# A change to a kernel

A Trainium2 kernel in raw Bass. Each change is traced through the code before it is run; then its result is given, and at the end why.

## The inputs

From the reference program:

~~~python
D_MODEL = 2048
BATCH = 1
SEQ = 256
DEPTH = 1
N_Q_HEADS = 16
N_KV_HEADS = 4
Q_GROUP = N_Q_HEADS // N_KV_HEADS
HEAD_DIM = 128
WINDOW = 128
BLOCK = 128
ATTN_WIDTH = N_Q_HEADS * HEAD_DIM
KV_WIDTH = N_KV_HEADS * HEAD_DIM
SSM_WIDTH = D_MODEL // 2
SSM_GROUP = 16
SSM_GROUPS = SSM_WIDTH // SSM_GROUP
SSM_STATE = 64
DT_MIN = 1e-3
DT_MAX = 1e-1
PEER_HEADS = 8
N_KEYS = 128
N_EXPERTS = N_KEYS * N_KEYS
PEER_QDIM = 256
PEER_HALF = PEER_QDIM // 2
PEER_TOPK = 16
PEER_TOKEN_BLOCK = 128
RMS_EPS = 1e-6
IN_WIDTH = ATTN_WIDTH + 2 * KV_WIDTH + SSM_WIDTH + 2 * D_MODEL
IN_SPLITS = (ATTN_WIDTH, ATTN_WIDTH + KV_WIDTH, ATTN_WIDTH + 2 * KV_WIDTH,
             ATTN_WIDTH + 2 * KV_WIDTH + SSM_WIDTH,
             ATTN_WIDTH + 2 * KV_WIDTH + SSM_WIDTH + D_MODEL)
DEPTH_2 = 2
GRID_W = 64
CTX_LEN = 256
Q_BLOCK = 128
ROPE_THETA = 10000.0
EPS = 1e-6
ALPHA = (2 * DEPTH_2) ** 0.25
BETA = (8 * DEPTH_2) ** -0.25
N_EVEN = (DEPTH_2 + 1) // 2
N_ODD = DEPTH_2 // 2
def setup_inputs(seed=0):
    out = dict(first_inputs(seed))
    for name, value in second_inputs(seed + 1).items():
        if name != "x":
            out[name + "_2"] = value
    return out
def setup_inputs(seed=0):
    import zlib
    import numpy as np
    out = dict(_drawn_inputs(seed))
    spreads = {}
    factors = {'mix_norm_g': 4.524,
     'q_norm_g': 8.0,
     'k_norm_g': 8.0,
     'attn_sink': 5.251,
     'ssm_a_re': 8.0,
     'ssm_b_re': 3.213,
     'ssm_b_im': 3.174,
     'ssm_c_re': 3.206,
     'ssm_c_im': 3.2,
     'ffn_norm_g': 3.051,
     'ctx_2': 8.0,
     'c_ctx_2': 4.546,
     'b_mod_2': 8.0,
     'a_q_norm_2': 8.0,
     'a_w_qb_2': 8.0,
     'a_kv_norm_2': 8.0,
     'a_w_kvb_2': 4.862,
     'c_w_in_2': 3.08,
     'c_q_norm_2': 8.0,
     'c_k_norm_2': 8.0,
     'c_w_out_2': 2.977}
    for name, (base, spread) in spreads.items():
        noise = np.random.default_rng([zlib.crc32(name.encode()), seed]).standard_normal(out[name].shape)
        drawn = base * np.exp(spread * noise) if base else spread * noise
        out[name] = __import__('jax').numpy.asarray(drawn.astype(out[name].dtype))
    for name, factor in factors.items():
        out[name] = (out[name] * factor).astype(out[name].dtype)
    return out
~~~

## The kernel

This version passes the check below. Parts that the changes do not touch are left out, as marked.

~~~python
from contextlib import ExitStack
import concourse.bass as bass
from concourse import mybir
import numpy as np
F32 = mybir.dt.float32
F32R = mybir.dt.float32r
U32 = mybir.dt.uint32
ALU = mybir.AluOpType
ACT = mybir.ActivationFunctionType
AX = mybir.AxisListType.X
P = 128
T = 256
D = 2048
KC = D // P
# ... lines 15 to 22 left out
ALPHA = float(4 ** 0.25)
# ... lines 24 to 37 left out
G0, N0, A0 = {}, {}, {}
# ... lines 39 to 58 left out
NVEC = (_v + 7) // 8 * 8
# ... lines 60 to 68 left out
class Tile:
    def __init__(self, phase, j, i=None, per=0, dper=None, acc=1, skip=0):
        self.i, self.gs = i, per
        self.ns = per if dper is None else dper
        g0 = G0[phase] + j + skip
        self.slot, self.g0 = g0 % RING, g0
        pat = MIXED.get(phase, [True])
        jd = sum(pat[t % len(pat)] for t in range(j + skip))
        self.n0 = N0[phase] + jd
        self.par = self.n0 % 2
        self.a0 = A0[phase] + (4 * jd if phase.startswith("mla") else jd)
    def loaded(self):
        return at(16 * (self.g0 // RING + 1), self.i, 16 * self.gs // RING)
    def done(self):
        return at(self.g0 + 1, self.i, self.gs)
    def bank(self):
        return self.a0 % 4
    def bank_free(self):
        return at(self.a0 // 4 + 1, self.i, self.ns // 4)
    def next(self):
        t = Tile.__new__(Tile)
        t.i, t.gs, t.ns, t.n0 = self.i, self.gs, self.ns, self.n0 + 1
        t.g0 = DENSE_AT[t.n0] if t.n0 < NDENSE else None
        t.slot = t.g0 % RING if t.g0 is not None else None
        t.par = t.n0 % 2
        return t
class Sig:
    def __init__(self, eng, sem):
        self.eng, self.sem, self.n, self.i, self.per, self.start = eng, sem, 0, None, 0, 0
    def inc(self, ins):
        ins.then_inc(self.sem, 1)
        self.n += 1
        return ins
    def now(self):
        return at(self.n, self.i, self.per)
    def link(self, ins):
        self.inc(ins)
        self.eng.wait_ge(self.sem, self.now())
class Loop:
# ... lines 108 to 115 left out
    def __exit__(self, *a):
        if a[0] is None:
            for s, per in self.sigs.items():
                assert s.n - s.start == per, (s.sem, s.n - s.start, per)
                s.n, s.i = s.start + per * self.times, None
        return self.f.__exit__(*a)
def build(nc, stream, vecs, consts, x_in, ctx_in, ssm_b, ssm_c, subkeys, out):
    es = ExitStack()
    with es:
# ... lines 125 to 127 left out
        def place(name, shape, dt, off):
            n = int(np.prod(shape[1:])) * 4
            assert base + off + n <= top, (name, off + n, top - base)
            mem[name] = nc.alloc_sbuf_tensor_at(name, shape, dt, offset=base + off)
            return mem[name]
        K = 1024
# ... lines 134 to 140 left out
        mods = place("mods", [P, 2, 48, 2], F32, o + 1792)
        Dd = (base + o + 1792 + 768 + 191) // 256 * 256 + 64 - base
# ... lines 143 to 157 left out
        cs = small[:, 32:64].rearrange("p (k s) -> p k s", s=2)
# ... lines 159 to 203 left out
        N2 = 2 * T
        xc = place("xc", [P, KC, T], F32, Dd + 16 * K)
        h2_hi = place("h2_hi", [P, KC, N2], F32R, Dd + 32 * K)
        h2_lo = place("h2_lo", [P, KC, N2], F32R, Dd + 64 * K)
        hm = place("hm", [P, KC, N2], F32, Dd + 96 * K)
        mx = place("mx", [P, KC, N2], F32, Dd + 96 * K)
        XX = place("XX", [P, KC, N2], F32, Dd)
# ... lines 211 to 213 left out
        lsq = place("lsq", [P, 2, N2], F32, CT)
        lrt = place("lrt", [P, 2, N2], F32, CT + 4 * K)
        cvc = place("cvc", [P, N2], F32, CT + 8 * K)
        cvu = place("cvu", [P, 2, T + 8], F32, CT + 10 * K)
        cva = place("cva", [P, N2], F32, CT)
        cvg = place("cvg", [P, N2], F32, CT + 2 * K)
        lh = place("lh", [P, 8, N2], F32R, Dd + 32 * K)
        ll = place("ll", [P, 8, N2], F32R, Dd + 48 * K)
        qn = place("qn", [P, 4, N2], F32, Dd + 64 * K)
        kn = place("kn", [P, 4, N2], F32, Dd + 72 * K)
        vn = place("vn", [P, 4, N2], F32, Dd + 80 * K)
        mrt = place("mrt", [P, 2, N2], F32, Dd + 88 * K)
        mst = place("mst", [P, 2, 16], F32, Dd + 92 * K)
# ... lines 227 to 235 stand in the diff
        csp = place("csp", [P, KC, 32], F32, Dd)
        mtmp = place("mtmp", [P, 512], F32, Dd + 2 * K)
        modf = mods[:].rearrange("p l m s -> p (l m s)")
        x_save = nc.dram_tensor("x_save", [P, KC, T], F32).ap()
        g_out = nc.dram_tensor("g_out", [8, P, 32, 64], F32).ap()
        def xt(a, n=1):
            return XX[:, a:a + n, T:N2]
# ... lines 243 to 247 left out
        def md(layer, part, k, seq):
            return mods[:, layer, 16 * part + k, seq:seq + 1]
        def mdd(layer, part, k, seq):
            return mods[:, layer, bass.ds(k + 16 * part, 1), seq]
        def V(name, c=0, n=1):
            a = VEC[name][0] + c
            return vec[:, a:a + n]
        def Vd(name, c):
            return vec[:, bass.ds(c + VEC[name][0], 1)]
        def C(name, a=0, b=None):
            s, n = CONST[name]
            return cst[:, s + a:s + (n if b is None else b)]
        banks = es.enter_context(nc.psum_tensor("banks", [P, 8, 512], F32))
        def bank(b, n=512, a=0):
            return banks[:, b, a:a + n]
        sems = {}
        def S(name):
            if name not in sems:
                sems[name] = es.enter_context(nc.semaphore(name))
            return sems[name]
# ... lines 268 to 270 left out
        acc_free = [S(f"acc_free{b}") for b in range(4)]
        HALF = BLK // 2
        def hi_split(act, t):
            if t.g0 is None:
                return
            act.wait_ge(tile_loaded[t.slot], t.loaded())
            if t.n0 >= 2:
                act.wait_ge(mm_done, at(DENSE_AT[t.n0 - 2] + 1, t.i, t.gs))
            for h in range(2):
                s = slice(h * HALF, (h + 1) * HALF)
                act.copy(w_hi[:, t.par, s], ring[:, t.slot, s]).then_inc(hi_done, 1)
        def lo_split(eng, t, h):
# ... lines 283 to 286 left out
            eng.tensor_tensor(w_lo[:, t.par, s], ring[:, t.slot, s], w_hi[:, t.par, s].bitcast(F32),
                              ALU.subtract).then_inc(lo_done[h], 1)
# ... lines 289 to 291 left out
        def dense(pe, t, xh, xl, n=T, b=None, before={}):
            if b is None:
                b = t.bank()
                pe.wait_ge(acc_free[b], t.bank_free())
            pe.wait_ge(lo_done[1], at(t.n0 + 1, t.i, t.ns))
            for k in range(BLK):
                if k in before:
                    before[k]()
                if k == HALF:
                    pe.wait_ge(lo_done[0], at(t.n0 + 1, t.i, t.ns))
                for w, x in ((w_hi, xh), (w_lo, xh), (w_hi, xl)):
                    m = pe.matmul(bank(b, n), w[:, t.par, k], x(k), start=(k == 0 and w is w_hi and x is xh),
                                  stop=(k == BLK - 1 and x is xl))
            m.then_inc(mm_done, 1)
# ... lines 306 to 311 left out
        def dense_slot(c0, v):
            return Tile("mix", MIX * c0 + mix_at(v, 0))
        def gate_banks(n):
            b = 2 * (n % 4)
            return banks[:, b:b + 2, :].rearrange("p b (t r) -> p (b t) r", r=P)
        def of_group(n, i, s):
# ... lines 318 to 323 stand in the diff
            for q in range(2):
                sp.dma_start(X[:, 8 * q:8 * q + 8], x_in[:, 8 * q:8 * q + 8]).then_inc(S(f"x_in{q}"), 16)
            for r in range(RING):
                sp.dma_start(ring[:, r], stream[r]).then_inc(tile_loaded[r], 16)
            with sp.Fori(1, NTILES // RING, 1) as i:
                for r in range(RING):
                    sp.wait_ge(mm_done, (i - 1) * RING + (r + 1))
                    sp.dma_start(ring[:, r], stream[i * RING + r]).then_inc(tile_loaded[r], 16)
# ... lines 332 to 337 stand in the diff
            act.dma_start(vec[:], vecs).then_inc(S("in_ready"), 16)
            act.dma_start(cst[:, 0:2 * P], consts[:, 0:2 * P]).then_inc(S("in_ready"), 16)
            act.dma_start(cst[:, 2 * P:], consts[:, 2 * P:]).then_inc(S("cst_in"), 16)
            def norm_square(r, q, n, dst):
                act.activation(dst, X[:, q:q + n], ACT.Square).then_inc(S("sq_ready"), 1)
            def norm_root(r, n):
                act.wait_ge(S("sum_done"), n + 4 * r)
                act.activation(rs[:, 0], bank(6, T), ACT.Sqrt, bias=V("eps"), scale=1.0 / D)\
                    .then_inc(S("root"), 1)
            def sqrt_table():
                act.activation(small[:, 8:9], V("eps"), ACT.Sqrt)
            act.wait_ge(S("in_ready"), 32)
            sqrt_table()
# ... lines 351 to 358 left out
            def split_hi(src, dst, ready, done, n=4, w=4, b0=0):
                for q in range(n):
                    if ready is not None:
                        act.wait_ge(ready, q + 1 + b0)
                    act.copy(dst[:, w * q:w * q + w], src[:, w * q:w * q + w]).then_inc(done, 1)
# ... lines 364 to 367 left out
            def tables(c0):
                act.wait_ge(S("phs_ready"), c0 + 1)
                act.activation(tab[c0 % 2][:], ph[:, 0:2], ACT.Sin, scale=TURN).then_inc(S("tab_ready"), 1)
            for j in range(8):
                hi_split(act, Tile("u", j).next())
                if j == 0:
                    act.activation(cs[:], V("cvec", 0, 32).rearrange("p (k s) -> p k s", s=2), ACT.Silu)\
                        .then_inc(S("cs_ready"), 1)
                    act.activation(s5w[:, 0], V("ssm_ls", 0, 64), ACT.Exp).then_inc(S("s5_act"), 1)
                if j == 2:
                    act.wait_ge(S("s5_dve"), 1)
                    act.activation(s5_r, s5w[:, 1], ACT.Exp).then_inc(S("s5_act"), 1)
                    act.activation(s5w[:, 6:8], s5w[:, 4:6], ACT.Sin, scale=TURN).then_inc(S("s5_act"), 1)
# ... lines 381 to 384 left out
            def mod_out(b):
                act.wait_ge(mm_done, Tile("mix", MIX * (b // 3) + mix_at((1, 4, 7)[b % 3], 1)).done())
                act.copy(mtmp[:], bank(7)).then_inc(S("mod_out"), 1)
            def mod_back(b):
                act.wait_ge(S("mod_turned"), b + 1)
                act.copy(modf[:, 8 * b:8 * b + 8], bank(7, 8)).then_inc(S("mod_read"), 1)
# ... lines 391 to 399 left out
            def gelu(c0):
                act.wait_ge(S("y_ready"), c0 + 1)
# ... lines 402 to 431 left out
            act.dma_start(C("nd"), consts[:, _nd:_nd + 512]).then_inc(S("back"), 16)
            gelu(7)
            def squares(g):
# ... lines 435 to 437 left out
                act.activation(sq5[:, 1:5], qku[:, 4 * g:4 * g + 4], ACT.Square).then_inc(S("sq5_ready"), 1)
# ... lines 439 to 461 left out
            def o_hi(q):
                act.wait_ge(S("o_ready"), 4 * q + 4)
                act.copy(h_hi[:, 4 * q:4 * q + 4], qku[:, 4 * q:4 * q + 4]).then_inc(S("o_hi_done"), 1)
            for h in range(HEADS):
# ... lines 466 to 470 left out
                act.activation(st[:, 6:8], st[:, 2:4], ACT.Exp, bias=V("sink", h)).then_inc(S("exp_done"), 1)
                hi_split(act, t.next())
                act.wait_ge(S("ptr_done"), h + 1)
                act.copy(prt[:], bank(6)).then_inc(S("prt_ready"), 1)
# ... lines 475 to 486 left out
            for j in range(KC):
                hi_split(act, Tile("attno", j).next())
                act.wait_ge(S("merged_ready"), j + 1)
                act.copy(m_hi[:, j], gates[:, j]).then_inc(S("m_hi_done"), 1)
# ... lines 491 to 533 left out
            act.sem_inc(S("acts_done"), 1)
            def gates_low(n, i=None, s=0):
# ... lines 536 to 538 left out
                for t in range(8):
                    act.activation(g_lo[:, n % 2, t], oh1[:, n % 2, t].bitcast(F32), ACT.Copy,
                                   scale=gp[:, 1, tokens(n, i, s, t, 1)].bitcast(F32))
                act.activation(g_hi[:, n % 2, 7], oh1[:, n % 2, 7].bitcast(F32), ACT.Copy,
                               scale=gp[:, 0, tokens(n, i, s, 7, 1)].bitcast(F32)).then_inc(S("g_lo_ready"), 1)
# ... lines 544 to 572 left out
            act.dma_start(C("rm"), consts[:, CONST["rm"][0]:CONST["rm"][0] + 1024]).then_inc(S("back"), 16)
            act.dma_start(C("rg"), consts[:, CONST["rg"][0]:CONST["rg"][0] + 512]).then_inc(S("back"), 16)
# ... lines 575 to 593 left out
            def mixer_in_hi(n, seqs):
                for q in range(4):
                    act.wait_ge(S("hm_ready"), q + 1 + 4 * n)
                    act.copy(h2_hi[:, 4 * q:4 * q + 4], hm[:, 4 * q:4 * q + 4]).then_inc(S("hm_hi"), 1)
# ... lines 598 to 601 left out
            for k in range(8):
                if k >= 2:
                    act.wait_ge(S("lsum_done"), k - 1)
                act.activation(lsq[:, k % 2], lat[:, k], ACT.Square).then_inc(S("lsq_ready"), 1)
# ... lines 606 to 610 left out
            with act.Fori(0, 8, 1) as i:
# ... lines 612 to 616 left out
                act.copy(cvc[:], bank(tc.bank())).then_inc(S("cvc_ready"), 1)
# ... lines 618 to 627 left out
            for q in range(4):
                act.copy(lh[:, 2 * q:2 * q + 2], lat[:, 2 * q:2 * q + 2]).then_inc(S("lh_done"), 1)
            def m_exp(n):
# ... lines 631 to 637 left out
                for b in range(2):
                    m_ = act.activation(msc[:, 2, b * T:(b + 1) * T], bank(6, T, b * T), ACT.Exp,
                                        bias=mst[:, n % 2, 2 + b:3 + b], accum_out=mst[:, n % 2, 6 + b:7 + b])
                m_.then_inc(S("mexp_done"), 1)
            def mx_high(q):
                if q == 2:
                    act.wait_ge(S("mpv_read"), 4)
                act.copy(h2_hi[:, 4 * q:4 * q + 4], mx[:, 4 * q:4 * q + 4]).then_inc(S("mx_hi"), 1)
            for hh in range(2):
# ... lines 647 to 660 left out
                for n in range(4 * hh, 4 * hh + 4):
                    act.wait_ge(S("mtr_done"), n + 1)
                    for b in range(2):
                        act.copy(mpt[:, b], bank(b)).then_inc(S("mpt_act"), 1)
# ... lines 665 to 668 left out
            def act_out(name, layer, n):
                act.wait_ge(S("mixed"), 1 + layer)
                src = mx if layer == 0 else q1
                for q in range(0 if layer else 3, 4):
                    act.copy(h2_hi[:, 4 * q:4 * q + 4, 0:n], src[:, 4 * q:4 * q + 4]).then_inc(S("mx_hi"), 1)
                if layer == 0:
                    act.wait_ge(S("x_saved"), 16)
                    act.dma_start(XX[:, :, 0:T], x_save).then_inc(S("xx_loaded"), 16)
# ... lines 677 to 703 stand in the diff
                act.activation(xt(0, 2), k1[:, j].rearrange("p (a t) -> p a t", a=2), ACT.Square)\
                    .then_inc(S("ksq_ready"), 1)
                act.wait_ge(S("ksum_done"), j + 1)
                act.activation(xt(2, 2), bank(4).rearrange("p (a t) -> p a t", a=2), ACT.Sqrt, bias=V("eps"),
                               scale=1.0 / P).then_inc(S("kroot"), 1)
            for j in range(4):
                hi_split(act, Tile("k1", j).next())
            for j in range(4):
                hi_split(act, Tile("v1", j).next())
                k_head_act(j)
            def q_square(h):
# ... lines 715 to 718 left out
                act.activation(head_slot(h, SQ), bank(t.bank(), T), ACT.Square).then_inc(S("qsq_ready"), 1)
# ... lines 720 to 737 left out
            hi_split(act, Tile("attn1", 0).next())
            gate_silu(0)
            for h in range(HEADS):
                for b in range(2):
                    act.wait_ge(S("h1max_ready"), 2 * h + b + 1)
                    act.activation(xt(2 * b, 2), bank(4 + b).rearrange("p (a t) -> p a t", a=2), ACT.Exp,
                                   bias=st[:, b:b + 1], accum_out=st[:, 4 + b:5 + b]).then_inc(S("h1exp_done"), 1)
                if h + 1 < HEADS:
                    hi_split(act, Tile("attn1", h + 1).next())
                    gate_silu(h + 1)
# ... lines 748 to 756 stand in the diff
                for q in range(2):
                    c = slice(4 * q, 4 * q + 4)
                    pool.wait_ge(S("h_hi_done"), 4 * r + q + 1)
                    pool.tensor_tensor(h_lo[:, c], ht[:, c], h_hi[:, c].bitcast(F32), ALU.subtract)\
                        .then_inc(S("h_pool"), 1)
            lo_split(pool, Tile("u", 0), 0)
            norm_lo(0)
# ... lines 764 to 831 left out
            with pool.Fori(0, 8, 1) as i:
                for j in range(4):
                    lo_split(pool, Tile("conv", j, i, 4).next(), 0)
            with pool.Fori(0, 2, 1) as i:
                for j in range(4):
                    lo_split(pool, Tile("agate", j, i, 4).next(), 0)
            for hh in range(2):
                for j in range(4 - hh):
                    lo_split(pool, Tile(f"mla{hh}", j).next(), 0)
# ... lines 841 to 846 stand in the diff
                with pool.Fori(0, cnt, 1) as i:
                    for j in range(4):
                        lo_split(pool, Tile(ph_, j, i, 4).next(), 0)
            for j in range(4):
                lo_split(pool, Tile("cout", 12 + j).next(), 0)
        @block.vector
        def _(dve):
            chain = Sig(dve, S("dve_chain"))
            for b in range(4):
                dve.sem_inc(acc_free[b], 1)
            dve.wait_ge(S("in_ready"), 32)
            chain.link(dve.tensor_scalar(small[:, 0:1], V("qg"), float(P) ** -0.5, None, ALU.mult))
            chain.link(dve.tensor_scalar(small[:, 9:10], V("cqn"), float(P) ** -0.5, None, ALU.mult))
# ... lines 860 to 863 left out
            def decay():
# ... lines 865 to 874 left out
                dve.tensor_tensor(W(5), W(9), W(8), ALU.subtract).then_inc(S("s5_dve"), 1)
# ... lines 876 to 945 left out
            for j in range(8):
# ... lines 947 to 953 left out
                if j == 1:
# ... lines 955 to 957 left out
                    dve.tensor_copy(csp[:, :, 0:2], cs[:]).then_inc(S("csp_ready"), 1)
# ... lines 959 to 965 left out
            dve.sem_inc(S("u_ready"), 1)
# ... lines 967 to 971 left out
            for tt in range(2):
                t = Tile("v", tt)
                dve.tensor_copy(v_tok[:, tt], bank(t.bank())).then_inc(acc_free[t.bank()], 1)
                dve.sem_inc(acc_free[Tile("v", 2 + tt).bank()], 1)
# ... lines 976 to 979 left out
            def demod(u):
# ... lines 981 to 987 left out
                dve.tensor_tensor(crossed, src, r[:, 1:2].to_broadcast([P, 2, T]), ALU.mult).then_inc(S("bu_free"), 1)
            def mix_add(u):
                dve.wait_ge(S("bu_free"), u + 1)
                dve.tensor_tensor(crossed[:, 1], td[:, 0], crossed[:, 1], ALU.add)
                dve.tensor_tensor(crossed[:, 0], td[:, 1], crossed[:, 0], ALU.subtract).then_inc(S("td_ready"), 1)
# ... lines 993 to 1196 left out
            def scale(n, i=None, s=0):
# ... lines 1198 to 1214 left out
            def up_dve(half):
                with Loop(dve, 16, {}) as i:
                    for j in range(4):
# ... lines 1218 to 1223 left out
                        dve.tensor_tensor(wp_lo[:, j % 2], ab[:, i * 4 + j], wp_hi[:, j % 2].bitcast(F32),
                                          ALU.subtract).then_inc(S("wp_ready"), 1)
# ... lines 1226 to 1233 left out
            for k in range(16):
# ... lines 1235 to 1237 left out
                dve.wait_ge(acc_free[t.bank()], t.bank_free() + 1)
# ... lines 1239 to 1248 left out
            def mixer_in(n, xs):
                for q in range(4):
                    for k in range(4 * q, 4 * q + 4):
                        for s_ in range(2):
                            m = dve.tensor_scalar(hm[:, k, s_ * T:(s_ + 1) * T], xs(k, s_), md(n, 1, k, s_),
                                                  md(n, 0, k, s_), ALU.mult, ALU.add)
                    m.then_inc(S("hm_ready"), 1)
                for q in range(4):
                    s_ = slice(4 * q, 4 * q + 4)
                    dve.wait_ge(S("hm_hi"), q + 1 + 4 * n)
                    dve.tensor_tensor(h2_lo[:, s_], hm[:, s_], h2_hi[:, s_].bitcast(F32), ALU.subtract)\
                        .then_inc(S("h2_ready"), 1)
            mixer_in(0, lambda k, s_: (X, xc)[s_][:, k])
            dve.wait_ge(S("x_saved"), 16)
            for j in range(9):
# ... lines 1264 to 1268 left out
                dve.sem_inc(S("lat_read"), 1)
# ... lines 1270 to 1283 left out
            dve.sem_inc(S("lat_normed"), 1)
            dve.sem_inc(S("cv_done"), 1)
            with Loop(dve, 8, {chain: 6}) as i:
# ... lines 1287 to 1294 left out
                dve.sem_inc(acc_free[tc.bank()], 1)
                dve.sem_inc(acc_free[tu.bank()], 1)
# ... lines 1297 to 1303 left out
                dve.sem_inc(acc_free[tb.bank()], 1)
                dve.wait_ge(S("cvg_ready"), at(1, i, 1))
                dve.sem_inc(acc_free[tg.bank()], 1)
                L(dve.tensor_tensor(mx[:, i], cva[:], cvg[:], ALU.mult))
                dve.sem_inc(S("cv_done"), 1)
# ... lines 1309 to 1311 left out
            for q in range(4):
                dve.wait_ge(S("lh_done"), q + 1)
                s_ = slice(2 * q, 2 * q + 2)
# ... lines 1315 to 1338 left out
            for hh in range(2):
# ... lines 1340 to 1347 left out
                if hh == 0:
                    for m in range(4):
                        dve.wait_ge(S("swap_done"), m + 2)
                        rotate(qr[:, m], bank(4 + m % 2), "rm", N2, N2, mrt[:, 0])
                        dve.sem_inc(S("qr_ready"), 1)
# ... lines 1353 to 1363 left out
            dve.sem_inc(S("mixed"), 1)
            def dve_out(name, layer, n):
                src = mx if layer == 0 else q1
                for q in range(4):
                    dve.wait_ge(S("mx_hi"), q + 1 + 4 * layer)
                    s_ = slice(4 * q, 4 * q + 4)
# ... lines 1370 to 1416 stand in the diff
                dve.wait_ge(mm_done, t.done())
                dve.tensor_copy(k1[:, j], bank(t.bank())).then_inc(acc_free[t.bank()], 1)
            def k_norm_dve(j):
                dve.wait_ge(S("kroot"), j + 1)
                L(dve.reciprocal(xt(4, 2), xt(2, 2)))
                dve.scalar_tensor_tensor(xt(6), k1[:, j, 0:T], V("ckn"), xt(4), ALU.mult, ALU.mult)\
                    .then_inc(S("kn_ready"), 1)
                L(dve.scalar_tensor_tensor(k1[:, j, T:N2], k1[:, j, T:N2], V("ckn"), xt(5), ALU.mult, ALU.mult))
                dve.wait_ge(S("kn_ready"), j + 1)
            def rope_dve(nrm, swapped, a, b, final):
                L(dve.tensor_tensor(a, swapped, C("rg", T, 2 * T), ALU.mult))
                L(dve.tensor_tensor(b, nrm, C("rg", 0, T), ALU.mult))
                return dve.tensor_tensor(final, a, b, ALU.add)
            def k_rope_dve(j):
                dve.wait_ge(S("kswap_done"), j + 1)
                rope_dve(xt(6), bank(5, T), xt(7), xt(8), k1[:, j, 0:T]).then_inc(S("k_done"), 1)
# ... lines 1433 to 1466 left out
            dve.sem_inc(S("h1_ready"), 1)
# ... lines 1468 to 1490 left out
            dve.sem_inc(S("mixed"), 1)
            dve_out("cout", 1, T)
        @block.tensor
        def _(pe):
# ... lines 1495 to 1503 left out
            for j in range(8):
                dense(pe, Tile("u", j), xh1, xl1, before={} if j else h_waits(0))
            def bu(u):
# ... lines 1507 to 1512 left out
                s_ = slice(32 * j, 32 * j + 32)
# ... lines 1514 to 1517 left out
            for j in range(4):
                t = Tile("v", j)
                wait_weights(pe, t)
                for tt in range(2):
                    o = Tile("v", tt)
                    if j == 0:
                        pe.wait_ge(acc_free[o.bank()], o.bank_free())
# ... lines 1525 to 1545 left out
            def ssm_out(u):
# ... lines 1547 to 1549 left out
                if v == 0 and c0:
                    pe.wait_ge(S("y_ready"), c0)
# ... lines 1552 to 1557 left out
            for u in range(UNITS):
# ... lines 1559 to 1563 left out
                for n, is_dense in enumerate(SLOTS[v]):
                    t = Tile("mix", MIX * c0 + mix_at(v, n))
                    if is_dense:
                        d = t.n0 - N0["mix"]
                        if d < 2:
                            pe.wait_ge(acc_free[d], A0["gate"] // 4 + 1)
# ... lines 1570 to 1639 left out
            for j in range(KC):
                dense(pe, Tile("wout", j), xm_hi, xm_lo,
                      before={4 * n: m_wait(4 * n + 4) for n in range(4)} if j == 0 else {})
# ... lines 1643 to 1671 left out
            pe.sem_inc(S("gate_mm"), 2)
# ... lines 1673 to 1717 left out
            def xh2(k): return h2_hi[:, k]
            def xl2(k): return h2_lo[:, k]
            pe.wait_ge(S("h2_ready"), 4)
# ... lines 1721 to 1723 left out
            pe.matmul(bank(5), C("perm_m"), rk[:], start=True, stop=True).then_inc(S("swap_done"), 1)
# ... lines 1725 to 1734 left out
            def m_scores(n):
                hp = slice(64 * (n % 2), 64 * (n % 2) + 64)
                for b in range(4):
# ... lines 1738 to 1742 left out
                    mm = pe.matmul(o_, qr[hp, n // 2, qt], rk[hp, ks], start=False, stop=True)
                    if b != 2:
                        mm.then_inc(S("msc_done"), 1)
            def m_turn(n):
# ... lines 1747 to 1750 left out
                for kc in range(2):
                    for b in range(2):
                        mm = pe.transpose(bank(2, P, kc * T + b * P),
                                          msc[:, 2, b * T + kc * P:b * T + (kc + 1) * P], C("ident"))
                mm.then_inc(S("mtr_done"), 1)
            def m_values(n):
# ... lines 1757 to 1759 left out
                for kc in range(4):
                    if kc % 2 == 0:
                        pe.wait_ge(S("mpt_act"), 2 * n + kc // 2 + 1)
                    mm = pe.matmul(bank(3, T), vn[:, kc, v_], mpt[:, kc // 2, kc % 2 * T:(kc % 2 + 1) * T],
                                   start=(kc == 0), stop=(kc == 3))
                mm.then_inc(S("mpv_done"), 1)
                pe.wait_ge(S("mpt_dve"), n + 1)
                for kc in range(2):
                    mm = pe.matmul(bank(3, T, T), vn[:, 2 + kc, v_], mpt[:, 2, kc * T:(kc + 1) * T],
                                   start=(kc == 0), stop=(kc == 1))
                mm.then_inc(S("mpv_done"), 1)
            pe.wait_ge(S("ll_done"), 4)
            for hh in range(2):
                if hh:
                    pe.wait_ge(S("mpv_read"), 4)
                for j in range(4 - hh):
# ... lines 1776 to 1778 left out
                    for m in range(4):
                        a = t.a0 + m
                        pe.wait_ge(acc_free[a % 4], a // 4 + 1)
                        for kc in range(4):
                            for n, (w, x) in enumerate(((w_hi, lh), (w_lo, lh), (w_hi, ll))):
                                f = dict(start=(kc + n == 0), stop=(kc == 3 and n == 2))
                                if j == 2:
                                    mm = pe.matmul(bank(a % 4), x_tok(lh if n < 2 else ll, c0 + kc, m),
                                                   w[:, t.par, 4 * kc:4 * kc + 4], **f)
                                else:
                                    mm = pe.matmul(bank(a % 4), w[:, t.par, 4 * kc + m], x[:, c0 + kc], **f)
                    mm.then_inc(mm_done, 1)
# ... lines 1791 to 1794 left out
                if hh == 0:
                    for m in range(4):
                        if m >= 2:
                            pe.wait_ge(S("qr_ready"), m - 1)
                        pe.matmul(bank(4 + m % 2), C("perm_m"), qr[:, m], start=True, stop=True)\
# ... lines 1800 to 1803 left out
                    if n % 4 < 3:
                        m_scores(n + 1)
                    m_turn(n)
                    m_values(n)
            def pe_out(name, layer, n):
                if layer:
                    pe.wait_ge(S("mx_ready"), 8)
# ... lines 1811 to 1832 stand in the diff
                for tt in range(4):
                    o = Tile("v1", tt)
                    if j == 0:
                        pe.wait_ge(acc_free[o.bank()], o.bank_free())
                    for c in range(4):
                        for n, (x, w) in enumerate(((h2_hi, w_hi), (h2_hi, w_lo), (h2_lo, w_hi))):
# ... lines 1839 to 1841 left out
            def k_sum(j):
                pe.wait_ge(S("ksq_ready"), j + 1)
                pe.matmul(bank(4), C("ones"), xt(0, 2), start=True, stop=True).then_inc(S("ksum_done"), 1)
            def k_swap(j):
                pe.wait_ge(S("kn_ready"), j + 1)
                pe.matmul(bank(5, T), C("perm_g"), xt(6), start=True, stop=True).then_inc(S("kswap_done"), 1)
# ... lines 1848 to 1900 left out
def lay_out(inp):
# ... lines 1902 to 1945 left out
    V = np.zeros((P, NVEC), f)
# ... lines 1947 to 2029 left out
~~~

## The check

Each version is built for the chip and then run in the instruction-level simulator with its race detector on. The run must end, and the outputs must be finite and agree with the reference within bounds. A version can fail by a data race, a semaphore race, a deadlock, NaN or inf, wrong values, a read of memory that it has not written, or a refusal by the build. The simulator fills memory that was never written with NaN and refuses most reads of bytes that still belong to an earlier tile. The race detector takes semaphore waits and drains, with what follows from them, as order. Queue order serves between TensorE's matmuls and transposes, except in the row-tile case below; on another engine it does not order a compute instruction's write after an earlier compute instruction's read, whatever the distance. It also counts as data races, when nothing orders them, two engines on one PSUM bank and 32-partition quadrant, reads included; two matmuls from different row tiles of one tiling mode into one bank and quadrant; and two Pool instructions in which different Q7 cores both read or both write the same 16 partitions, the cores being counted from each operand's start partition. A wait on an engine's compute instruction covers its earlier compute instructions. Most reads of SBUF or PSUM bytes last written under another tensor's name are refused, padding included.

## Change 1, to the kernel above

~~~diff
--- before.py
+++ after.py
@@ -227,9 +227,11 @@
         qr = place("qr", [P, 4, N2], F32, Dd)
         msc = place("msc", [P, 3, N2], F32, Dd + 8 * K)
         mpt = place("mpt", [P, 3, N2], F32, CT)
+        acc = place("acc", [P, 2, N2], F32, Dd + 96 * K)
+        lns = place("lns", [P, 4, N2], F32, Dd + 100 * K)
         lnm = place("lnm", [P, N2], F32, Dd + 112 * K)
         lnr = place("lnr", [P, 2, N2], F32, Dd + 114 * K)
-        lns = place("lns", [P, 2, 4, N2], F32, Dd + 96 * K)
+        hmr = place("hmr", [P, 4, N2], F32, Dd + 118 * K)
         k1 = place("k1", [P, KVH, N2], F32, Dd + 96 * K)
         v1 = place("v1", [P, 4, N2], F32, Dd + 104 * K)
         q1 = place("q1", [P, HEADS, T], F32, Dd + 112 * K)
@@ -318,6 +320,7 @@
             return lambda c: at(n + c, i, s)
         def tokens(n, i, s, a=0, m=8):
             return slice(8 * n + a, 8 * n + a + m) if i is None else bass.ds(i * 8 * s + 8 * n + a, m)
+        CENTER = {5: (0, 1), 6: (2, 3), 7: (4, 5), 8: (6, 7), 9: (8, 9), **{k: (k,) for k in range(10, 16)}}
         block = es.enter_context(nc.Block())
         @block.sync
         def _(sp):
@@ -332,6 +335,10 @@
             for g in range(NTILES // RING * RING, NTILES):
                 sp.wait_ge(mm_done, g - RING + 1)
                 sp.dma_start(ring[:, g % RING], stream[g]).then_inc(tile_loaded[g % RING], 16)
+            for q in range(4):
+                sp.wait_ge(S("out_ready"), 4 * q + 4)
+                sp.dma_start(out[:, 4 * q:4 * q + 4], XX[:, 4 * q:4 * q + 4, 0:T]).then_inc(S("stored"), 16)
+            sp.wait_ge(S("stored"), 64)
         @block.scalar
         def _(act):
             chain = Sig(act, S("act_chain"))
@@ -677,27 +684,51 @@
                     act.dma_start(XX[:, :, T:N2], ctx_in).then_inc(S("xx_loaded"), 16)
                     act.wait_ge(S("xx_loaded"), 32)
                 for q in range(4):
-                    x = XX[:, 4 * q:4 * q + 4, 0:n]
-                    act.activation(x, x, ACT.Copy, scale=ALPHA).then_inc(S("xx_scaled"), 1)
-                with act.Fori(0, 4 if layer == 0 else 3, 1) as i:
-                    for j in range(4):
-                        hi_split(act, Tile(name, j, i, 4).next())
-                if layer:
-                    for j in range(4):
-                        hi_split(act, Tile(name, 12 + j).next())
-                act.wait_ge(S("ln_sum"), 1 + layer)
-                act.activation(lnm[:, 0:n], bank(6, n), ACT.Copy, scale=1.0 / D).then_inc(S("ln_mean"), 1)
-                for q in range(4):
-                    act.wait_ge(S("ln_cent"), q + 1 + 4 * layer)
-                    if q >= 2:
-                        act.wait_ge(S("ln_sqsum"), q - 1 + 4 * layer)
-                    act.activation(lns[:, q % 2, :, 0:n], XX[:, 4 * q:4 * q + 4, 0:n], ACT.Square)\
-                        .then_inc(S("ln_sq"), 1)
-                act.wait_ge(S("ln_sqsum"), 4 + 4 * layer)
-                act.activation(lnr[:, 0, 0:n], bank(7, n), ACT.Sqrt, bias=V("eps"), scale=1.0 / D)\
-                    .then_inc(S("ln_root"), 1)
+                    if layer == 0:
+                        x = XX[:, 4 * q:4 * q + 4, 0:n]
+                        m = act.activation(x, x, ACT.Copy, scale=ALPHA)
+                    else:
+                        for k in range(4 * q, 4 * q + 4):
+                            x = XX[:, k, 0:n]
+                            m = act.activation(x, x, ACT.Identity, bias=V("lnb", k), scale=V("lng", k))
+                    m.then_inc(S("xx_scaled"), 1)
+                def square(i):
+                    act.wait_ge(S("ln_cent"), 16 * layer + i + 1)
+                    if i >= 4:
+                        act.wait_ge(S("ln_sqadd"), 15 * layer + max(1, i - 4))
+                    act.activation(lns[:, i % 4, 0:n], XX[:, i, 0:n], ACT.Square).then_inc(S("ln_sq"), 1)
+                def mean(r, count):
+                    act.wait_ge(S("ln_sum"), 3 * layer + r + 1)
+                    act.activation(lnm[:, 0:n], bank(6, n), ACT.Copy, scale=1.0 / count).then_inc(S("ln_mean"), 1)
+                for k in range(16):
+                    hi_split(act, Tile(name, k).next())
+                    if k == 5:
+                        mean(0, 4 * P)
+                    for i in CENTER.get(k - 1, ()):
+                        square(i)
+                    if k == 14:
+                        sqrt_table()
+                square(15)
+                mean(1, D)
+                act.wait_ge(S("ln_acc"), 4 + 4 * layer)
+                act.activation(lnr[:, 0, 0:n], lnr[:, 0, 0:n], ACT.Sqrt, bias=V("eps")).then_inc(S("ln_root"), 1)
             act_out("aout", 0, N2)
-            mixer_in_hi(1, 2)
+            def next_in(k):
+                act.wait_ge(S("y_ready"), k + 1)
+                if k >= 4:
+                    act.wait_ge(S("h2_pool") if k % 2 == 0 else S("h2_ready"), (k - 4) // 2 + 1 + 4 * (k % 2))
+                for s_ in range(2):
+                    m = act.activation(hmr[:, k % 4, s_ * T:(s_ + 1) * T], XX[:, k, s_ * T:(s_ + 1) * T], ACT.Identity,
+                                       bias=md(1, 0, k, s_), scale=md(1, 1, k, s_))
+                chain.inc(m)
+            def next_hi(k):
+                act.wait_ge(chain.sem, k + 1)
+                act.copy(h2_hi[:, k], hmr[:, k % 4]).then_inc(S("hm_hi"), 1)
+            next_in(0)
+            for k in range(16):
+                if k < 15:
+                    next_in(k + 1)
+                next_hi(k)
             def k_head_act(j):
                 t = Tile("k1", j)
                 act.wait_ge(acc_free[t.bank()], t.a0 // 4 + 2)
@@ -748,9 +779,10 @@
                 act.wait_ge(S("h1tr_done"), h + 1)
                 act.copy(xt(4, 2), bank(6).rearrange("p (a t) -> p a t", a=2)).then_inc(S("h1pt_act"), 1)
             act_out("cout", 1, T)
-            act.wait_ge(S("out_ready"), 4)
-            act.dma_start(out, XX[:, :, 0:T]).then_inc(S("stored"), 16)
-            act.wait_ge(S("stored"), 16)
+            for k in range(16):
+                act.wait_ge(S("y_ready"), 16 + k + 1)
+                x = XX[:, k, 0:T]
+                act.activation(x, x, ACT.Identity, bias=V("lnb", 16 + k), scale=V("lng", 16 + k)).then_inc(S("out_ready"), 1)
         @block.gpsimd
         def _(pool):
             def norm_lo(r):
@@ -841,6 +873,10 @@
             with pool.Fori(0, 4, 1) as i:
                 for j in range(4):
                     lo_split(pool, Tile("aout", j, i, 4).next(), 0)
+            for k in range(0, 16, 2):
+                pool.wait_ge(S("hm_hi"), 4 + k + 1)
+                pool.tensor_tensor(h2_lo[:, k], hmr[:, k % 4], h2_hi[:, k].bitcast(F32), ALU.subtract)\
+                    .then_inc(S("h2_pool"), 1)
             for j in range(8):
                 lo_split(pool, Tile("k1", j).next(), 0)
             for ph_, cnt in (("q1", 4), ("attn1", 4), ("cout", 3)):
@@ -1370,47 +1406,84 @@
                     dve.tensor_tensor(h2_lo[:, s_, 0:n], src[:, s_], h2_hi[:, s_, 0:n].bitcast(F32), ALU.subtract)\
                         .then_inc(S("mx_ready"), 1)
                 dve.wait_ge(S("xx_scaled"), 4 + 4 * layer)
-                def step(j, i, k):
-                    t = Tile(name, j, i, 4)
+                def center(i):
+                    x = XX[:, i, 0:n]
+                    dve.tensor_tensor(x, x, lnm[:, 0:n], ALU.subtract).then_inc(S("ln_cent"), 1)
+                def add_centred(i):
+                    dve.wait_ge(S("ln_cent"), 16 * layer + i + 1)
+                    if i:
+                        L(dve.tensor_tensor(acc[:, 0, 0:n], XX[:, 0, 0:n] if i == 1 else acc[:, 0, 0:n], XX[:, i, 0:n],
+                                            ALU.add))
+                def add_square(i):
+                    dve.wait_ge(S("ln_sq"), 16 * layer + i + 1)
+                    if i == 0:
+                        return
+                    m = dve.tensor_tensor(acc[:, 1, 0:n], lns[:, 0, 0:n] if i == 1 else acc[:, 1, 0:n],
+                                          lns[:, i % 4, 0:n], ALU.add)
+                    m.then_inc(S("ln_sqadd"), 1)
+                    dve.wait_ge(S("ln_sqadd"), 15 * layer + i)
+                for k in range(16):
+                    t = Tile(name, k)
                     lo_split(dve, t.next(), 1)
                     dve.wait_ge(mm_done, t.done())
                     for s_ in range(n // T):
                         x = XX[:, k, s_ * T:(s_ + 1) * T]
-                        gcol = md(layer, 2, k, s_) if i is None else mdd(layer, 2, k, s_)
-                        m = dve.scalar_tensor_tensor(x, bank(t.bank(), T, s_ * T), gcol, x, ALU.mult, ALU.add)
+                        m = dve.scalar_tensor_tensor(x, bank(t.bank(), T, s_ * T), md(layer, 2, k, s_), x, ALU.mult, ALU.add)
                     m.then_inc(acc_free[t.bank()], 1)
-                with dve.Fori(0, 4 if layer == 0 else 3, 1) as i:
-                    for j in range(4):
-                        step(j, i, i * 4 + j)
-                if layer:
-                    for j in range(4):
-                        step(12 + j, None, 12 + j)
-                for b in range(4):
-                    e = A0[name] + 16 - 4 + b
-                    dve.wait_ge(acc_free[e % 4], e // 4 + 2)
-                dve.sem_inc(S("z_ready"), 1)
-                dve.wait_ge(S("ln_mean"), 1 + layer)
-                for q in range(4):
-                    x = XX[:, 4 * q:4 * q + 4, 0:n]
-                    dve.tensor_tensor(x, x, lnm[:, 0:n].unsqueeze(1).to_broadcast([P, 4, n]), ALU.subtract)\
-                        .then_inc(S("ln_cent"), 1)
+                    dve.wait_ge(acc_free[t.bank()], t.bank_free() + 1)
+                    if 0 < k < 4:
+                        L(dve.tensor_tensor(acc[:, 0, 0:n], XX[:, 0, 0:n] if k == 1 else acc[:, 0, 0:n], XX[:, k, 0:n],
+                                            ALU.add))
+                    if k == 3:
+                        dve.sem_inc(S("ln_acc"), 1)
+                    if k == 5:
+                        dve.wait_ge(S("ln_mean"), 2 * layer + 1)
+                    for i in CENTER.get(k, ()):
+                        center(i)
+                    for i in CENTER.get(k - 1, ()):
+                        add_square(i)
+                    for i in CENTER.get(k, ()):
+                        add_centred(i)
+                dve.sem_inc(S("ln_acc"), 1)
+                add_square(15)
+                dve.sem_inc(S("ln_acc"), 1)
+                dve.wait_ge(S("ln_mean"), 2 * layer + 2)
+                L(dve.tensor_tensor(lnr[:, 0, 0:n], lnm[:, 0:n], lnm[:, 0:n], ALU.mult))
+                dve.wait_ge(S("ln_sum"), 3 * layer + 3)
+                dve.scalar_tensor_tensor(lnr[:, 0, 0:n], bank(7, n), 1.0 / D, lnr[:, 0, 0:n], ALU.mult, ALU.subtract)\
+                    .then_inc(S("ln_acc"), 1)
                 dve.wait_ge(S("ln_root"), 1 + layer)
                 L(dve.reciprocal(lnr[:, 1, 0:n], lnr[:, 0, 0:n]))
-                for q in range(4):
-                    for k in range(4 * q, 4 * q + 4):
-                        x = XX[:, k, 0:n]
-                        m = dve.scalar_tensor_tensor(x, x, V("lng", 16 * layer + k), lnr[:, 1, 0:n], ALU.mult, ALU.mult)
-                    L(m)
-                    for k in range(4 * q, 4 * q + 4):
-                        x = XX[:, k, 0:n]
-                        m = dve.tensor_scalar(x, x, V("lnb", 16 * layer + k), None, ALU.add)
-                    if layer:
-                        m.then_inc(S("out_ready"), 1)
-                    else:
-                        L(m)
+                def shift(k):
+                    x = XX[:, k, 0:n]
+                    chain.inc(dve.tensor_tensor(x, x, lnm[:, 0:n], ALU.subtract))
+                    return chain.now()
+                def lo_odd(k):
+                    dve.wait_ge(S("hm_hi"), 4 + k + 1)
+                    dve.tensor_tensor(h2_lo[:, k], hmr[:, k % 4], h2_hi[:, k].bitcast(F32), ALU.subtract)\
+                        .then_inc(S("h2_ready"), 1)
+                ahead = shift(0)
+                for k in range(16):
+                    shifted = ahead
+                    if k < 15:
+                        ahead = shift(k + 1)
+                    dve.wait_ge(chain.sem, shifted)
+                    x = XX[:, k, 0:n]
+                    dve.tensor_tensor(x, x, lnr[:, 1, 0:n], ALU.mult).then_inc(S("y_ready"), 1)
+                    if layer == 0 and k >= 4 and k % 2 == 0:
+                        lo_odd(k - 3)
+                if layer == 0:
+                    lo_odd(13)
+                    lo_odd(15)
+            sc, sh = mods[:, 1, 16:32], mods[:, 1, 0:16]
+            both = lambda name: V(name, 0, 16).unsqueeze(2).to_broadcast([P, 16, 2])
+            L(dve.tensor_tensor(cs, sc, both("lnb"), ALU.mult))
+            L(dve.tensor_tensor(sh, sh, cs, ALU.add))
+            L(dve.tensor_tensor(sc, sc, both("lng"), ALU.mult))
+            for name in ("lng", "lnb"):
+                L(dve.tensor_scalar(V(name, 0, 16), V(name, 0, 16), ALPHA, None, ALU.mult))
             dve_out("aout", 0, N2)
-            mixer_in(1, lambda k, s_: XX[:, k, s_ * T:(s_ + 1) * T])
-            dve.wait_ge(S("h2_ready"), 8)
+            dve.wait_ge(S("h2_ready"), 12)
             for j in range(4):
                 t = Tile("k1", j)
                 lo_split(dve, t.next(), 1)
@@ -1811,22 +1884,23 @@
                 xh, xl = (lambda k: h2_hi[:, k, 0:n]), (lambda k: h2_lo[:, k, 0:n])
                 def x_wait(q):
                     return lambda: pe.wait_ge(S("mx_ready"), q + 1)
+                def acc_sum(r, b, a):
+                    pe.wait_ge(S("ln_acc"), 4 * layer + r + 1)
+                    pe.matmul(bank(b, n), C("ones"), acc[:, a, 0:n], start=True, stop=True).then_inc(S("ln_sum"), 1)
                 for j in range(16):
                     dense(pe, Tile(name, j), xh, xl, n,
                           before={4 * q: x_wait(q) for q in range(4)} if j + layer == 0 else {})
-                pe.wait_ge(S("z_ready"), 1 + layer)
-                for k in range(16):
-                    mm = pe.matmul(bank(6, n), C("ones"), XX[:, k, 0:n], start=(k == 0), stop=(k == 15))
-                mm.then_inc(S("ln_sum"), 1)
-                for q in range(4):
-                    pe.wait_ge(S("ln_sq"), q + 1 + 4 * layer)
-                    for k in range(4):
-                        mm = pe.matmul(bank(7, n), C("ones"), lns[:, q % 2, k, 0:n], start=(q + k == 0), stop=(q + k == 6))
-                    mm.then_inc(S("ln_sqsum"), 1)
+                    if j == 4:
+                        acc_sum(0, 6, 0)
+                pe.wait_ge(S("ln_mean"), 2 * layer + 1)
+                acc_sum(1, 6, 0)
+                acc_sum(2, 7, 1)
+            def next_wait(k):
+                sem, c = (S("h2_ready"), 4) if k % 2 else (S("h2_pool"), 0)
+                return lambda: pe.wait_ge(sem, c + k // 2 + 1)
             pe_out("aout", 0, N2)
-            pe.wait_ge(S("h2_ready"), 8)
             for j in range(4):
-                dense(pe, Tile("k1", j), xh2, xl2, N2)
+                dense(pe, Tile("k1", j), xh2, xl2, N2, before={} if j else {k: next_wait(k) for k in range(16)})
             def v1_tile(j):
                 t = Tile("v1", j)
                 wait_weights(pe, t)
~~~

### Trace

**Step 1, the diff hunk by hunk.**
- Placements: `acc` at Dd+96K (4K), `lns` at 100K (8K), `hmr` at 118K (8K), over `mx`/`hm`/`k1`/`v1`/`q1`.
- `CENTER`: at which tile each chunk is centred.
- sync: four stores of `out` on `out_ready`, `stored` to 64.
- scalar `act_out`: layer 1 scales with `lng`/`lnb`; `square`, `mean`, an unrolled `hi_split` loop, `ln_acc`.
- scalar: `next_in`/`next_hi` replace `mixer_in_hi(1, 2)`, on `y_ready`, `h2_pool`, `h2_ready`, `chain`, `hm_hi`.
- scalar end: affine on XX after `y_ready`, then `out_ready`.
- gpsimd: even chunks of `h2_lo`, `h2_pool`.
- vector: unrolled `dve_out`, running sums, `shift`, `y_ready`, `lo_odd`; folding of `lng`/`lnb` into `mods`.
- tensor: `acc_sum` into banks 6 and 7; k1's first tile waits per chunk.

**Step 2, placements.** `acc` covers 96..100K, `lns` 100..108K, `lnm` 112..114K, `lnr` 114..118K, `hmr` 118..126K. None overlap each other and all lie inside the 96..128K of `mx`. Does a write of `acc` meet a pending read of `mx`? DVE first writes `acc` at k=1, after `dve.wait_ge(mm_done, t.done())`. PE's tile 0 had waited `mx_ready` up to 4, so every subtraction that reads `mx` is done. The order is there. Each of `acc`, `lns`, `hmr` is written under its own name before it is read.

**Step 3, running sums and squares.** At k=1,2,3 DVE sums chunks 0..3 with `L`, and then `sem_inc(ln_acc)` follows a completed link. PE after j=4 waits `ln_acc` 1 and writes bank 6; ACT's `mean(0, 4 * P)` waits `ln_sum` 1; DVE at k=5 waits `ln_mean` 1 before `center(0)` and `center(1)`. The rewrite of `acc[:, 0]` at i=1 comes behind that wait, so PE's read has ended. `square(4)` reuses slot 0 after `ln_sqadd` 1, which is `add_square(1)`, reader of slots 0 and 1. `square(9)` waits 5, the add of chunk 5 in slot 1. `square(15)` waits 11, the add of chunk 11. Fifteen increments per layer match `15 * layer`.

**Step 4, deadlock in that loop?** ACT k=5 hands out the hi half of tile 6 after tile 4 is done, then waits for `acc_sum(0)`, which PE issues after j=4. DVE k=6 waits `ln_sq` 2, given by ACT k=6 after `ln_cent` 2 from DVE k=5. ACT k=10 does `square(9)`, needing `ln_sqadd` 5, from DVE k=8. No cycle appears.

**Step 5, second mean and variance.** `ln_acc` steps are 1 (k=3), 2 (after chunk 15's link), 3 (after `ln_sqadd` 15) and 4 (the subtraction). PE waits `ln_mean` 1 before it overwrites bank 6. `lnm` is rewritten after `ln_sum` 2, which follows `ln_cent` 16. The variance is sumsq/D minus the mean squared, with one PSUM input on DVE, which is allowed. Bank 6 is read by ACT and bank 7 by DVE, so those two reads do not share a bank.

**Step 6, folded affine.** The next input is y·(g·sc) + (b·sc + sh), and the residual is y·(ALPHA·g) + ALPHA·b. The code computes `cs` from the old `sc`, adds it to `sh`, then scales `sc`, then multiplies the first 16 columns of both vectors by ALPHA. The algebra agrees; layer 1's columns start at 16 and stay untouched.

**Step 7, `y_ready`.** Which values does this semaphore hold when the new waits run? DVE now does `dve.tensor_tensor(x, x, lnr[:, 1, 0:n], ALU.mult).then_inc(S("y_ready"), 1)`, and ACT does `act.wait_ge(S("y_ready"), k + 1)` for layer 0 and `16 + k + 1` at the end. These numbers suppose a start of zero. `S(name)` returns the cached semaphore for a name, so any earlier user of "y_ready" shares it. There is one: `gelu(c0)` begins with `act.wait_ge(S("y_ready"), c0 + 1)`, and `gelu(7)` is called on the same ACT queue. That wait needs 8. PE also waits it with `c0`. The increments stand in left-out lines, but ACT cannot pass `gelu(7)` with fewer than 8. No clear is printed, and the literal values in `gelu` show plain counting.

**Step 8, following the value.** ACT leaves `act_out("aout", 0, N2)` after issuing the Sqrt that raises `ln_root`. It reaches `next_in(0)` with `y_ready` at least 8, needing 1. The wait passes at once. ACT reads `XX[:, 0, 0:T]` and `XX[:, 0, T:N2]`. DVE meanwhile waits `ln_root`, takes the reciprocal, runs `shift(0)` on `XX[:, 0]` and then multiplies it by `lnr[:, 1]`. Nothing orders ACT's read against either write. The same holds for k=1, 2 and 3, which have no second wait. k=4 waits `h2_pool` 1, which pool gives after `hm_hi` 5 from ACT; that does not bring in DVE's write of chunk 4. Chunk 8 needs 9 and so waits only for chunk 0's new increment.

**Step 9, could another wait supply the order?** ACT's last wait on DVE before `next_in` is `ln_acc` 4, which precedes the shift. `next_hi` waits only ACT's own `chain`. So no other edge exists. The values would also be wrong, since un-normalised chunks would enter `hmr`.

**Step 10, the remaining places.** `next_hi` waits `k + 1` on ACT's chain, right only if nothing linked it earlier; any such lines are left out. Slot reuse of `hmr`: k=5 waits `h2_ready` 5, which is `lo_odd(1)`; k=15 waits 10, which is `lo_odd(11)`; both agree. DVE's 12 is 4 plus eight odd chunks. The final loop waits 17..32, which the offset of 8 makes early as well: chunk 0 would pass with the eight old and nine layer-0 increments. It would read and write `XX[:, 0]` in place against DVE's shift. Stores count 4 × 16 = 64.

**Step 11, forecast.** The sums, banks and slots hold. The reuse of `y_ready` with counts from zero lets ACT read XX while DVE may still write it, with no ordering edge on any schedule. The race detector should report XX between ACT's Identity and DVE's subtraction or multiplication. Wrong values would follow behind it. No two increments compete for one wait in the printed code, so a data race is the likelier name than a semaphore race.

Verdict before the run: it fails with a data race (chance of passing: 4 in 100).

### Result

The version failed with a data race.

~~~text
RaceCondition: Single-core race (core 0)
WRITE(XX_111) without proper synchronization with prior op READ(XX_111) which is Activation instruction #1840, but this WRITE is only synchronized with Activation instructions through #1839.
Prior Instruction I-2809 : ACT Activation wait:S[y_ready]>=1 out=[dt.float32@hmr_134_set:[[2048, 128], [1, 256]]] in=[dt.float32@XX_111_set:[[8192, 128], [1, 256]], dt.float32@mods_55_set+96:[[192, 128], [1, 1]], dt.float32@mods_55_set+128:[[192, 128], [1, 1]], 0] func=ActivationFunctionType.Identity 
Current Instruction I-9047 : DVE TensorTensor wait:S[dve_chain]>=726 out=[dt.float32@XX_111_set:[[8192, 128], [1, 512]]] in=[dt.float32@XX_111_set:[[8192, 128], [1, 512]], dt.float32@lnm_132_set:[[512, 128], [1, 512]]] op=AluOpType.subtract  update:S[dve_chain]++1
~~~

## Trying a fix

Steps 7 and 8 found this: Activation #1840 is `next_in(0)`, passing `S[y_ready]>=1` on the eight old counts, and I-9047 is `shift(0)`. A repair needs a semaphore starting at zero. Step 10's `chain.sem` wait of `k + 1` likely slips the same way; it needs the recorded count.

~~~diff
--- before.py
+++ after.py
@@ -715,5 +715,5 @@
             act_out("aout", 0, N2)
             def next_in(k):
-                act.wait_ge(S("y_ready"), k + 1)
+                act.wait_ge(S("ln_y_ready"), k + 1)
                 if k >= 4:
                     act.wait_ge(S("h2_pool") if k % 2 == 0 else S("h2_ready"), (k - 4) // 2 + 1 + 4 * (k % 2))
@@ -722,12 +722,14 @@
                                        bias=md(1, 0, k, s_), scale=md(1, 1, k, s_))
                 chain.inc(m)
-            def next_hi(k):
-                act.wait_ge(chain.sem, k + 1)
+                return chain.now()
+            def next_hi(k, made):
+                act.wait_ge(chain.sem, made)
                 act.copy(h2_hi[:, k], hmr[:, k % 4]).then_inc(S("hm_hi"), 1)
-            next_in(0)
+            ahead = next_in(0)
             for k in range(16):
+                made = ahead
                 if k < 15:
-                    next_in(k + 1)
-                next_hi(k)
+                    ahead = next_in(k + 1)
+                next_hi(k, made)
             def k_head_act(j):
                 t = Tile("k1", j)
@@ -781,5 +783,5 @@
             act_out("cout", 1, T)
             for k in range(16):
-                act.wait_ge(S("y_ready"), 16 + k + 1)
+                act.wait_ge(S("ln_y_ready"), 16 + k + 1)
                 x = XX[:, k, 0:T]
                 act.activation(x, x, ACT.Identity, bias=V("lnb", 16 + k), scale=V("lng", 16 + k)).then_inc(S("out_ready"), 1)
@@ -1470,5 +1472,5 @@
                     dve.wait_ge(chain.sem, shifted)
                     x = XX[:, k, 0:n]
-                    dve.tensor_tensor(x, x, lnr[:, 1, 0:n], ALU.mult).then_inc(S("y_ready"), 1)
+                    dve.tensor_tensor(x, x, lnr[:, 1, 0:n], ALU.mult).then_inc(S("ln_y_ready"), 1)
                     if layer == 0 and k >= 4 and k % 2 == 0:
                         lo_odd(k - 3)
~~~

Only the normalising multiply raises `ln_y_ready`, 16 times per layer, so waits 1 to 16 and 17 to 32 name the right chunk and put ACT after both DVE writes. The recorded chain count equals `k + 1` if nothing came before and is right otherwise. Risks are one more semaphore, a name already taken in left-out lines, and a later fault hidden so far, such as a scratch overlap; the printed counts show none. Chance of passing: 82 in 100.

The patched version passed the check.

The run confirms that a counter of its own for the normalised chunks, in both ACT waits, cures the race; the patched version was not run on a chip. It adds no order beyond the intended one and gives up no overlap of the change. "the eight old counts" should read at least eight, by `gelu(7)`. Nor does a repair need a semaphore that starts at zero: keeping "y_ready" and raising every new wait by its true earlier total would order the same accesses. The recorded `chain` count rested on a guess at left-out lines; no run tested that hunk alone, so its need is not proven.

## Why change 1 failed

The rule comes from the code: one name is one semaphore, and `wait_ge` tests a running total. Before the change DVE read XX itself in `mixer_in(1, ...)`, behind its own link `L(m)`, and ACT read only `hm`, behind `hm_ready`. A chip would be harmed: the overview page of the Trainium skill calls unsynchronized concurrent access to the same memory a real hazard.

The trace in hindsight. The forecast was right, and steps 7 and 8 decided it. Step 9's "So no other edge exists" does not hold at chunk 5. At k=5 ACT waits `h2_ready` 5, which is `lo_odd(1)`, and DVE issues that after `shift(5)` and the multiplication of chunk 4, so this wait does bring in DVE writes of XX. It comes after the read that the message reports.

Step 10 is right that "the eight old and nine layer-0 increments" already make the 17 that chunk 0 needs. Layer 0 gives 16 in all, so with the old eight at least 24 stand by then, and the early pass holds all the more. That second early wait is gone in the patched version, which waits "ln_y_ready" there.

The exact earlier count of "y_ready" rested on left-out increments; at least 8 follows from `gelu(7)`. Step 10 left open whether ACT's `chain` starts at zero. The patched version waits the recorded count, which is right for either start, so its pass does not settle that question.

To carry over. When a change adds waits with literal counts on a cached, named semaphore, search the whole kernel for earlier uses of that name. If there are any, add their final count to each threshold or use a semaphore of its own.
